# A change to a kernel

A Trainium2 kernel in Tile. Each change is traced through the code before it is run; then its result is given, and at the end why.

## The inputs

From the reference program:

~~~python
D_MODEL = 1024
BATCH = 1
SEQ = 512
DEPTH = 2
HEAD_DIM = 64
ROPE_THETA = 10000.0
NORM_EPS = 1e-6
BLOCK = 128
A_HEADS = 6
IDX_HEADS = 8
IDX_DIM = 64
TOPK_MAX = 256
B_GROUPS = ((128, 1), (512, 4), (2048, 16))
B_HEADS_PER_GROUP = 4
B_HEADS = B_HEADS_PER_GROUP * len(B_GROUPS)
C_HEADS = 8
C_KV_HEADS = 2
C_WINDOW = 128
N_BRANCHES = 3
D_FF = 4 * D_MODEL
IN_WIDTHS = (A_HEADS * HEAD_DIM, HEAD_DIM, HEAD_DIM,
             IDX_HEADS * IDX_DIM, IDX_DIM, IDX_HEADS,
             B_HEADS * HEAD_DIM, B_HEADS * HEAD_DIM, B_HEADS * HEAD_DIM,
             C_HEADS * HEAD_DIM, C_KV_HEADS * HEAD_DIM, C_KV_HEADS * HEAD_DIM,
             N_BRANCHES * D_MODEL)
IN_WIDTH = sum(IN_WIDTHS)
kernel_name = "hybrid_gated_dsa_dilated_sinkswa"
_drawn_inputs = setup_inputs
def setup_inputs(seed: int = 0) -> dict:
    key = jax.random.key(seed)
    ks = jax.random.split(key, 15)
    def normal(k, shape, scale):
        return jax.random.normal(k, shape, jnp.float32) * scale
    def gain(k, shape):
        return 1.0 + 0.05 * jax.random.normal(k, shape, jnp.float32)
    x = normal(ks[0], (BATCH, SEQ, D_MODEL), 1.0)
    positions = jnp.tile(jnp.arange(SEQ, dtype=jnp.int32)[None, :], (BATCH, 1))
    return {
        "x": x,
        "positions": positions,
        "attn_norm": gain(ks[1], (DEPTH, D_MODEL)),
        "w_in": normal(ks[2], (DEPTH, D_MODEL, IN_WIDTH), D_MODEL ** -0.5),
        "idx_k_norm": gain(ks[3], (DEPTH, IDX_DIM)),
        "sinks": normal(ks[4], (DEPTH, C_HEADS), 0.5),
        "w_a": normal(ks[5], (DEPTH, A_HEADS * HEAD_DIM, D_MODEL), (A_HEADS * HEAD_DIM) ** -0.5),
        "w_b": normal(ks[6], (DEPTH, B_HEADS_PER_GROUP * HEAD_DIM, D_MODEL), (B_HEADS_PER_GROUP * HEAD_DIM) ** -0.5),
        "w_c": normal(ks[7], (DEPTH, C_HEADS * HEAD_DIM, D_MODEL), (C_HEADS * HEAD_DIM) ** -0.5),
        "w_o": normal(ks[8], (DEPTH, D_MODEL, D_MODEL), D_MODEL ** -0.5),
        "mlp_norm": gain(ks[9], (DEPTH, D_MODEL)),
        "w_up": normal(ks[10], (DEPTH, D_MODEL, D_FF), D_MODEL ** -0.5),
        "w_down": normal(ks[11], (DEPTH, D_FF, D_MODEL), D_FF ** -0.5),
        "final_norm": gain(ks[12], (D_MODEL,)),
    }
def setup_inputs(seed=0):
    import zlib
    import numpy as np
    out = dict(_drawn_inputs(seed))
    spreads = {}
    factors = {'idx_k_norm': 3.559, 'sinks': 8.0}
    for name, (base, spread) in spreads.items():
        noise = np.random.default_rng([zlib.crc32(name.encode()), seed]).standard_normal(out[name].shape)
        drawn = base * np.exp(spread * noise) if base else spread * noise
        out[name] = __import__('jax').numpy.asarray(drawn.astype(out[name].dtype))
    for name, factor in factors.items():
        out[name] = (out[name] * factor).astype(out[name].dtype)
    return out
~~~

## The kernel

This version passes the check below.

~~~python
import math
from fractions import Fraction
from contextlib import ExitStack
from itertools import chain
import numpy as np
import concourse.bacc as _bacc
import concourse.bass as bass
import concourse.tile as tile
from concourse import mybir
from concourse._compat import with_exitstack
from concourse.bass_utils import run_bass_kernel_spmd
from concourse.masks import make_identity
F32 = mybir.dt.float32
F32R = mybir.dt.float32r
BF16 = mybir.dt.bfloat16
I32 = mybir.dt.int32
AF = mybir.ActivationFunctionType
ALU = mybir.AluOpType
P = 128
T = 512
NT = 4
D = 1024
NK = 8
HD = 64
DEPTH = 2
EPS = 1e-6
NEG = -1.0e30
TAKEN = -3.0e38
TOPK = 128
SC = 0.125
OFF_A, OFF_IQ, OFF_IK = 0, 512, 1024
OFF_BQ, OFF_BK, OFF_BV = 1096, 1864, 2632
OFF_CQ, OFF_CK = 3400, 3912
OFF_G = 4168
def f32(ap):
    return ap.bitcast(F32)
class Trunk:
    def __init__(self, ctx, tc, ins, out, dbg=None):
        self.tc, self.nc, self.ins, self.out = tc, tc.nc, ins, out
        self.dbg = dbg or {}
        pool = lambda n, **kw: ctx.enter_context(tc.tile_pool(name=n, **kw))
        self.cp = pool("cp", bufs=1)
        self.sb = pool("sb", bufs=2)
        self.ps = pool("ps", bufs=2, space=bass.MemoryType.PSUM)
        self.dr = pool("dr", bufs=1, space=bass.MemoryType.DRAM)
        self.n = 0
    def uid(self, s):
        self.n += 1
        return f"{s}_{self.n}"
    BUFS = dict(a=17, raw=2, hi=5, lo=5, t=6, sg=4, pt=3, lg=3, st=24, mb=3)
    def st(self, shape, tag, dt=F32, bufs=None):
        return self.sb.tile(shape, dt, tag=tag, name=self.uid(tag), bufs=bufs or self.BUFS[tag])
    def arena(self, shape, dt=F32R):
        return self.st(shape, "a", dt)
    def psum(self, shape, tag):
        return self.ps.tile(shape, F32, tag=tag, name=self.uid("ps" + tag),
                            bufs=dict(g=3, l=2, t=2, o=1)[tag])
    def dump(self, name, ap):
        if name in self.dbg:
            self.nc.sync.dma_start(self.dbg[name], ap)
    def consts(self):
        nc, cp = self.nc, self.cp
        self.ident = cp.tile([P, P], F32, name="ident")
        make_identity(nc, self.ident)
        w = self.st([P, 4, P], "t")
        nc.gpsimd.memset(w, 0.0)
        le, gt, ge, d16 = (w[:, i, :] for i in range(4))
        tri = lambda o, pat, cm, base: nc.gpsimd.affine_select(
            out=o, in_=o, pattern=[[pat, P]], compare_op=ALU.is_ge, fill=NEG,
            base=base, channel_multiplier=cm)
        tri(le, -1, 1, 0)
        tri(gt, 1, -1, -1)
        tri(ge, 1, -1, 0)
        it = self.st([P, P], "t", I32)
        nc.gpsimd.iota(it, pattern=[[-1, P]], base=P, channel_multiplier=1)
        nc.vector.tensor_scalar(it, it, 3, None, op0=ALU.bitwise_and)
        nc.vector.tensor_copy(d16, it)
        nc.vector.tensor_scalar(d16, d16, 0.5, NEG, op0=ALU.is_gt, op1=ALU.mult)
        tri(d16, -1, 1, 0)
        self.m_le = cp.tile([P, P], BF16, name="m_le")
        nc.vector.tensor_copy(self.m_le, le)
        self.m_c = cp.tile([P, 2, P], BF16, name="m_c")
        self.m_b0 = cp.tile([P, 2, P], BF16, name="m_b0")
        self.m_b1 = cp.tile([P, 2, P], BF16, name="m_b1")
        for m, x, y in ((self.m_c, gt, le), (self.m_b0, ge, le), (self.m_b1, le, d16)):
            nc.vector.tensor_copy(m[:, 0, :], x)
            nc.vector.tensor_copy(m[:, 1, :], y)
        self.mhalf = cp.tile([P, 1], F32, name="mhalf")
        nc.gpsimd.memset(self.mhalf, -0.5)
        sel = cp.tile([4, 2, P], F32, name="sel")
        nc.gpsimd.memset(sel, 1.0)
        for pr in range(2):
            s2 = sel[:, pr, :]
            nc.gpsimd.affine_select(out=s2, in_=s2, pattern=[[1, P]], compare_op=ALU.is_ge,
                                    fill=0.0, base=pr * P, channel_multiplier=-64)
            nc.gpsimd.affine_select(out=s2, in_=s2, pattern=[[-1, P]], compare_op=ALU.is_ge,
                                    fill=0.0, base=63 - pr * P, channel_multiplier=64)
        self.sel = cp.tile([4, 2, P], F32R, name="selr")
        nc.vector.tensor_copy(self.sel, sel)
    def rope_tables(self):
        nc, cp = self.nc, self.cp
        pos = cp.tile([P, NT], I32, name="pos")
        nc.sync.dma_start(pos, self.ins["positions"].rearrange("o (b p) -> p (o b)", p=P))
        posf = cp.tile([P, NT], F32, name="posf")
        nc.vector.tensor_copy(posf, pos)
        inv = cp.tile([P, 32], F32, name="inv")
        vals = (10000.0 ** (-np.arange(32) / 32)).astype(np.float32)
        for i in range(32):
            nc.gpsimd.memset(inv[:, i : i + 1], float(vals[i]))
        n = NT * 32
        ft = lambda: self.st([P, n], "t")
        v = nc.vector
        ang = self.arena([P, n], F32)
        for b in range(NT):
            v.tensor_scalar(ang[:, b * 32 : b * 32 + 32], inv, posf[:, b : b + 1], None, op0=ALU.mult)
        whole = self.arena([P, n], I32)
        v.tensor_copy(whole, ang)
        wf = self.arena([P, n], F32)
        v.tensor_copy(wf, whole)
        s3 = self.arena([P, n], F32)
        v.tensor_tensor(s3, ang, wf, op=ALU.subtract)
        v.tensor_scalar(s3, s3, float(np.float32(1 / (2 * math.pi))), None, op0=ALU.mult)
        s1 = self.arena([P, n], F32)
        s2 = self.arena([P, n], F32)
        inv2pi = Fraction(INV_2PI_NUM, 1 << 160)
        for j in range(4):
            c = (inv2pi * (1 << (8 * j))) % 1
            c1 = Fraction(int(c * (1 << 12)), 1 << 12)
            c2 = Fraction(int((c - c1) * (1 << 24)), 1 << 24)
            c3 = c - c1 - c2
            pi = self.st([P, n], "t", I32)
            if j == 0:
                v.tensor_scalar(pi, whole, 255, None, op0=ALU.bitwise_and)
            elif j < 3:
                v.tensor_scalar(pi, whole, 8 * j, 255, op0=ALU.arith_shift_right, op1=ALU.bitwise_and)
            else:
                v.tensor_scalar(pi, whole, 24, None, op0=ALU.arith_shift_right)
            pf = ft()
            v.tensor_copy(pf, pi)
            if j == 0:
                v.tensor_scalar(s1, pf, float(c1), None, op0=ALU.mult)
                v.tensor_scalar(s2, pf, float(c2), None, op0=ALU.mult)
            else:
                v.scalar_tensor_tensor(s1, pf, float(c1), s1, op0=ALU.mult, op1=ALU.add)
                v.scalar_tensor_tensor(s2, pf, float(c2), s2, op0=ALU.mult, op1=ALU.add)
            v.scalar_tensor_tensor(s3, pf, float(c3), s3, op0=ALU.mult, op1=ALU.add)
        def frac(x):
            xi = self.st([P, n], "t", I32)
            v.tensor_copy(xi, x)
            xf = ft()
            v.tensor_copy(xf, xi)
            v.tensor_tensor(x, x, xf, op=ALU.subtract)
        def wrap(x):
            g = ft()
            v.tensor_scalar(g, x, 0.5, None, op0=ALU.is_gt)
            v.tensor_tensor(x, x, g, op=ALU.subtract)
            g = ft()
            v.tensor_scalar(g, x, -0.5, None, op0=ALU.is_lt)
            v.tensor_tensor(x, x, g, op=ALU.add)
        frac(s1)
        wrap(s1)
        v.tensor_tensor(s2, s2, s3, op=ALU.add)
        v.tensor_tensor(s1, s1, s2, op=ALU.add)
        wrap(s1)
        self.cos = cp.tile([P, NT, 64], F32, name="cos")
        self.sin = cp.tile([P, NT, 64], F32, name="sin")
        two_pi = float(np.nextafter(np.float32(2 * math.pi), np.float32(0)))
        s1v = s1.rearrange("p (b d) -> p b d", d=32)
        nc.scalar.activation(self.sin[:, :, 32:64], s1v, AF.Sin, scale=two_pi)
        nc.vector.tensor_scalar(self.sin[:, :, 0:32], self.sin[:, :, 32:64], -1.0, None, op0=ALU.mult)
        v.tensor_scalar(s1, s1, 0.25, None, op0=ALU.add)
        wrap(s1)
        for h in range(2):
            nc.scalar.activation(self.cos[:, :, h * 32 : h * 32 + 32], s1v, AF.Sin, scale=two_pi)
    def norm(self, h, gb):
        nc = self.nc
        ss = self.st([P, 1], "st")
        junk = self.arena([P, D], F32)
        nc.scalar.activation(junk, h, AF.Square, accum_out=ss)
        ms = self.st([P, 1], "st")
        nc.vector.tensor_scalar(ms, ss, 1.0 / D, EPS, op0=ALU.mult, op1=ALU.add)
        rs = self.st([P, 1], "st")
        nc.gpsimd.tensor_tensor(rs, ms, self.mhalf, op=ALU.pow)
        u = junk
        nc.vector.scalar_tensor_tensor(u, h, rs, gb, op0=ALU.mult, op1=ALU.mult)
        return u
    def gain(self, ap):
        gb = self.arena([P, D], F32)
        self.nc.sync.dma_start(gb, ap.partition_broadcast(P))
        return gb
    def norm_T(self, h, gb, tb, uT):
        nc = self.nc
        u = self.norm(h, gb)
        for half in range(2):
            ps = self.psum([P, 4, P], "t")
            for i in range(4):
                k = half * 4 + i
                nc.tensor.transpose(ps[:, i, :], u[:, k * P : (k + 1) * P], self.ident)
            hi = uT["hi"][:, half * 4 : half * 4 + 4, tb * P : (tb + 1) * P]
            lo = uT["lo"][:, half * 4 : half * 4 + 4, tb * P : (tb + 1) * P]
            nc.scalar.copy(hi, ps)
            nc.vector.tensor_tensor(lo, ps, f32(hi), op=ALU.subtract)
    def load(self, parts, width):
        nc = self.nc
        raw = self.st([P, 1024], "raw")
        for dst, src in parts:
            nc.sync.dma_start(dst(raw), src)
        hi = self.st([P, 1024], "hi", F32R)
        lo = self.st([P, 1024], "lo", F32R)
        nc.scalar.copy(hi[:, :width], raw[:, :width])
        nc.vector.tensor_tensor(lo[:, :width], raw[:, :width], f32(hi[:, :width]), op=ALU.subtract)
        return hi, lo
    def load_chunk(self, w, k0, nk, cols):
        n = sum(c for _, c in cols)
        out = []
        for k in range(k0, k0 + nk, 2):
            parts = []
            off = 0
            for c0, c in cols:
                def dst(raw, off=off, c=c):
                    return raw[:, : 2 * n].rearrange("p (k n) -> p k n", k=2)[:, :, off : off + c]
                parts.append((dst, w[k * P : (k + 2) * P, c0 : c0 + c].rearrange("(k p) n -> p k n", p=P)))
                off += c
            hi, lo = self.load(parts, 2 * n)
            for i in range(2):
                out.append((hi[:, i * n : (i + 1) * n], lo[:, i * n : (i + 1) * n]))
        return out
    def mm3(self, out, lhs, rhs, start, stop):
        nc = self.nc
        (lh, ll), (rh, rl) = lhs, rhs
        nc.tensor.matmul(out, lh, rh, start=start, stop=False)
        nc.tensor.matmul(out, lh, rl, start=False, stop=False)
        nc.tensor.matmul(out, ll, rh, start=False, stop=stop)
    def gemm_tok(self, uT, w, cols, tbs, evac):
        n = sum(c for _, c in cols)
        wk = self.load_chunk(w, 0, NK, cols)
        for tb in tbs:
            ps = self.psum([P, T], "g")
            for k in range(NK):
                lhs = tuple(uT[x][:, k, tb * P : (tb + 1) * P] for x in ("hi", "lo"))
                self.mm3(ps[:, :n], lhs, wk[k], k == 0, k == NK - 1)
            evac(tb, ps)
            yield
    def rope(self, src, tb, nh, dup=1):
        nc = self.nc
        x = src.rearrange("p (h two d) -> p h two d", two=2, d=32)
        c = self.cos[:, tb : tb + 1, :].to_broadcast([P, nh, 64])
        s = self.sin[:, tb : tb + 1, :].rearrange("p o (two d) -> p o two d", two=2).to_broadcast([P, nh, 2, 32])
        t1 = self.st([P, T], "t")
        t2 = self.st([P, T], "t")
        v1 = t1[:, : nh * 64].rearrange("p (h d) -> p h d", d=64)
        v2 = t2[:, : nh * 64].rearrange("p (h two d) -> p h two d", two=2, d=32)
        nc.vector.tensor_tensor(v1, src.rearrange("p (h d) -> p h d", d=64), c, op=ALU.mult)
        nc.vector.tensor_tensor(v2, x[:, :, ::-1, :], s, op=ALU.mult)
        v2 = t2[:, : nh * 64].rearrange("p (h d) -> p h d", d=64)
        if dup == 1:
            nc.vector.tensor_tensor(v1, v1, v2, op=ALU.add)
            return t1
        o = self.st([P, T], "t")
        ov = o[:, : nh * dup * 64].rearrange("p (h e d) -> p h e d", e=dup, d=64)
        nc.vector.tensor_tensor(
            ov, v1.unsqueeze(2).to_broadcast([P, nh, dup, 64]),
            v2.unsqueeze(2).to_broadcast([P, nh, dup, 64]), op=ALU.add)
        return o
    def transposes(self, src, n):
        ps = self.psum([P, 4, P], "t")
        for i in range(n):
            self.nc.tensor.transpose(ps[:, i, :], src[:, i * P : (i + 1) * P], self.ident)
        return ps
    def stack_q(self, roped, nh):
        nc = self.nc
        q = self.arena([P, 8, P])[:, :nh, :]
        np_ = nh // 2
        ps = self.transposes(roped, np_)
        for e in range(2):
            src = ps[e * 64 : e * 64 + 64, :np_, :]
            hi = q[0:64, e::2, :]
            nc.scalar.copy(hi, src)
            nc.vector.tensor_tensor(q[64:128, e::2, :], src, f32(hi), op=ALU.subtract)
        return q
    def dup_k(self, roped, n, tb, dst):
        nc = self.nc
        ps = self.transposes(roped, n)
        for i in range(n):
            hi = dst[i][:, 0, tb * P : (tb + 1) * P]
            nc.scalar.copy(hi, ps[:, i, :])
            nc.vector.tensor_tensor(dst[i][:, 1, tb * P : (tb + 1) * P], ps[:, i, :], f32(hi), op=ALU.subtract)
    def stack_v(self, src, dst):
        nc = self.nc
        nc.scalar.copy(dst[:, 0:64], src)
        nc.vector.tensor_tensor(dst[:, 64:128], src, f32(dst[:, 0:64]), op=ALU.subtract)
    def qk(self, out, q, k, c0, n):
        nc = self.nc
        nc.tensor.matmul(out, q, k[:, 0, c0 : c0 + n], start=True, stop=False)
        nc.tensor.matmul(out, q, k[:, 1, c0 : c0 + n], start=False, stop=True)
    def softmax(self, ps_list, masks, n, init=None, sink=None, normalize=True):
        nc = self.nc
        nh = len(ps_list)
        lg = self.st([P, 1024], "lg")
        nm = self.st([P, 4], "st")
        den = self.st([P, 4], "st")
        for i, ps in enumerate(ps_list):
            li = lg[:, i * n : (i + 1) * n]
            nc.vector.tensor_tensor_reduce(
                out=li, in0=ps, in1=masks[i], scale=-SC, scalar=init[i] if init else 3.0e38,
                op0=ALU.add, op1=ALU.min, accum_out=nm[:, i : i + 1])
        for i in range(nh):
            li = lg[:, i * n : (i + 1) * n]
            nc.scalar.activation(li, li, AF.Exp, bias=nm[:, i : i + 1], scale=-1.0, accum_out=den[:, i : i + 1])
        if sink is not None:
            es = self.st([P, 4], "st")
            nc.vector.tensor_tensor(es[:, :nh], sink, nm[:, :nh], op=ALU.add)
            nc.scalar.activation(es[:, :nh], es[:, :nh], AF.Exp)
            nc.vector.tensor_tensor(den[:, :nh], den[:, :nh], es[:, :nh], op=ALU.add)
        if normalize:
            rd = self.st([P, 4], "st")
            nc.vector.reciprocal(rd[:, :nh], den[:, :nh])
            for i in range(nh):
                li = lg[:, i * n : (i + 1) * n]
                nc.vector.tensor_scalar(li, li, rd[:, i : i + 1], None, op0=ALU.mult)
        return lg, nm, den
    def split_pt(self, ps, n):
        nc = self.nc
        pt = self.st([P, 2, T], "pt", F32R)
        nc.scalar.copy(pt[:, 0, :n], ps)
        nc.vector.tensor_tensor(pt[:, 1, :n], ps, f32(pt[:, 0, :n]), op=ALU.subtract)
        return pt
    def av_shared(self, pts, vs, n):
        nc = self.nc
        ps = self.psum([P, T], "o")
        for i, (pt, v) in enumerate(zip(pts, vs)):
            nc.tensor.matmul(ps[:, :n], v, pt[:, 0, :n], start=i == 0, stop=False)
            nc.tensor.matmul(ps[:, :n], v, pt[:, 1, :n], start=False, stop=i == len(pts) - 1)
        return ps
    def put_o(self, ps, heads, qb, oT):
        nc = self.nc
        n = len(heads) * P
        t = self.st([P, T], "t")
        nc.scalar.copy(t[0:64, :n], ps[64:128, :n])
        for i, hd in enumerate(heads):
            o = oT(hd // 2)[(hd % 2) * 64 : (hd % 2) * 64 + 64, qb * P : (qb + 1) * P]
            nc.vector.tensor_tensor(o, ps[0:64, i * P : (i + 1) * P], t[0:64, i * P : (i + 1) * P], op=ALU.add)
    def idx_project(self, uT, w):
        self.iq = {}
        def ev(tb, ps):
            self.iq[tb] = self.stack_q(self.rope(ps, tb, 8), 8)
        yield from self.gemm_tok(uT, w, [(OFF_IQ, 512)], range(1, NT), ev)
    def small_project(self, uT, w, l):
        nc = self.nc
        self.ikd = self.arena([P, 2, T])
        self.ckd = [self.arena([P, 2, T]) for _ in range(2)]
        self.cv = self.arena([P, NT, 2, P])
        self.iw = {}
        def ev(tb, ps):
            sq = self.st([P, 64], "st64", bufs=4)
            ss = self.st([P, 1], "st")
            nc.scalar.activation(sq, ps[:, 0:64], AF.Square, accum_out=ss)
            ms = self.st([P, 1], "st")
            nc.vector.tensor_scalar(ms, ss, 1.0 / HD, EPS, op0=ALU.mult, op1=ALU.add)
            rs = self.st([P, 1], "st")
            nc.gpsimd.tensor_tensor(rs, ms, self.mhalf, op=ALU.pow)
            ikn = self.st([P, 64], "st64", bufs=4)
            nc.vector.scalar_tensor_tensor(ikn, ps[:, 0:64], rs, self.ikg[l], op0=ALU.mult, op1=ALU.mult)
            iw = self.st([P, 8], "iw", bufs=8)
            nc.vector.tensor_scalar(iw, ps[:, 64:72], float(np.float32(8 ** -0.5)), None, op0=ALU.mult)
            self.iw[tb] = iw
            self.dup_k(self.rope(ikn, tb, 1, dup=2), 1, tb, [self.ikd])
            self.dup_k(self.rope(ps[:, 72:200], tb, 2, dup=2), 2, tb, self.ckd)
            for g in range(2):
                self.stack_v(ps[:, 200 + 64 * g : 264 + 64 * g], self.cv[:, tb, g, :])
        yield from self.gemm_tok(uT, w, [(OFF_IK, 72), (OFF_CK, 256)], range(NT), ev)
    def idx_score(self):
        nc = self.nc
        self.score = {}
        a2, a1 = self.arena([P, D], F32), self.arena([P, D], F32)
        accs = {3: a2[:, 0:T], 2: a1[:, 0:T], 1: a2[:, T:D]}
        for qb in (3, 2, 1):
            n = (qb + 1) * P
            acc = accs[qb]
            for h in range(8):
                ps = self.psum([P, T], "l")
                self.qk(ps[:, :n], self.iq[qb][:, h, :], self.ikd, 0, n)
                rel = self.st([P, T], "t")
                nc.scalar.activation(rel[:, :n], ps[:, :n], AF.Relu, scale=SC)
                wcol = self.iw[qb][:, h : h + 1]
                if h == 0:
                    nc.vector.tensor_scalar(acc[:, :n], rel[:, :n], wcol, None, op0=ALU.mult)
                else:
                    nc.vector.scalar_tensor_tensor(acc[:, :n], rel[:, :n], wcol, acc[:, :n], op0=ALU.mult, op1=ALU.add)
                yield
            dg = acc[:, qb * P : n]
            nc.vector.tensor_tensor(dg, dg, self.m_le, op=ALU.add)
            self.score[qb] = acc
            self.dump(f"score{qb}", acc)
            yield
    def topk(self):
        nc = self.nc
        self.mask_a = {0: self.m_le}
        for qb in (1, 2, 3):
            n = (qb + 1) * P
            acc = self.score[qb]
            for r in range(TOPK // 8):
                m8 = self.st([P, 8], "m8", bufs=4)
                nc.vector.max(out=m8, in_=acc[:, :n])
                nc.vector.match_replace(out=acc[:, :n], in_to_replace=m8, in_values=acc[:, :n], imm_value=TAKEN)
                yield
            mb = self.st([P, T], "mb", BF16)
            nc.vector.tensor_scalar(mb[:, :n], acc[:, :n], -2.0e38, NEG, op0=ALU.is_gt, op1=ALU.mult)
            self.mask_a[qb] = mb
            yield
    def a_project(self, uT, w):
        self.aq = {}
        self.akd = self.arena([P, 2, T])
        self.av = self.arena([P, NT, P])
        def ev(tb, ps):
            self.stack_v(ps[:, 448:512], self.av[:, tb, :])
            r = self.rope(ps[:, :448], tb, 7)
            self.aq[tb] = self.stack_q(r, 6)
            k2 = self.st([P, T], "t")
            self.nc.vector.tensor_copy(
                k2[:, :P].rearrange("p (e d) -> p e d", e=2),
                r[:, 384:448].unsqueeze(1).to_broadcast([P, 2, 64]))
            self.dup_k(k2, 1, tb, [self.akd])
        yield from self.gemm_tok(uT, w, [(OFF_A, 512)], range(NT), ev)
    def a_attend(self):
        nc = self.nc
        self.oA = [self.arena([P, 2, T], F32), self.arena([P, 2, T], F32)]
        oT = lambda p: self.oA[p // 2][:, p % 2, :]
        for qb in range(NT):
            n = (qb + 1) * P
            for h0 in (0, 3):
                lgs = []
                for hs in ((h0, h0 + 1), (h0 + 2,)):
                    pss = []
                    for h in hs:
                        ps = self.psum([P, T], "l")
                        self.qk(ps[:, :n], self.aq[qb][:, h, :], self.akd, 0, n)
                        pss.append(ps[:, :n])
                    lg, _, _ = self.softmax(pss, [self.mask_a[qb][:, :n]] * len(hs), n)
                    lgs += [lg[:, i * n : (i + 1) * n] for i in range(len(hs))]
                    yield
                pts = []
                for sb in range(qb + 1):
                    ps = self.psum([P, 4, P], "t")
                    for i in range(3):
                        nc.tensor.transpose(ps[:, i, :], lgs[i][:, sb * P : (sb + 1) * P], self.ident)
                    pts.append(self.split_pt(ps.rearrange("p h q -> p (h q)")[:, : 3 * P], 3 * P))
                    yield
                ps = self.av_shared(pts, [self.av[:, sb, :] for sb in range(qb + 1)], 3 * P)
                self.put_o(ps, [h0, h0 + 1, h0 + 2], qb, oT)
                yield
    def c_project(self, uT, w):
        self.cq = {}
        def ev(tb, ps):
            self.cq[tb] = self.stack_q(self.rope(ps, tb, 8), 8)
        yield from self.gemm_tok(uT, w, [(OFF_CQ, 512)], range(NT), ev)
    def c_attend(self, l):
        nc = self.nc
        self.oC = [self.arena([P, 2, T], F32), self.arena([P, 2, T], F32)]
        oT = lambda p: self.oC[p // 2][:, p % 2, :]
        for qb in range(NT):
            b0 = max(qb - 1, 0)
            nb = qb - b0 + 1
            n = nb * P
            mask = self.m_c.rearrange("p b c -> p (b c)")[:, 2 * P - n :]
            for g in range(2):
                pss = []
                for i in range(4):
                    if i % 2 == 0:
                        ps = self.psum([P, T], "l")
                    o = ps[:, (i % 2) * 256 : (i % 2) * 256 + n]
                    self.qk(o, self.cq[qb][:, 4 * g + i, :], self.ckd[g], b0 * P, n)
                    pss.append(o)
                lg, _, _ = self.softmax(
                    pss, [mask] * 4, n,
                    init=[self.nsink[l][:, 4 * g + i : 4 * g + i + 1] for i in range(4)],
                    sink=self.sink[l][:, 4 * g : 4 * g + 4])
                yield
                pts = []
                for sb in range(nb):
                    ps = self.psum([P, 4, P], "t")
                    for i in range(4):
                        nc.tensor.transpose(ps[:, i, :], lg[:, i * n + sb * P : i * n + (sb + 1) * P], self.ident)
                    pts.append(self.split_pt(ps.rearrange("p h q -> p (h q)"), T))
                    yield
                ps = self.av_shared(pts, [self.cv[:, b0 + sb, g, :] for sb in range(nb)], T)
                self.put_o(ps, [4 * g + i for i in range(4)], qb, oT)
                yield
    def b_alloc(self):
        self.stat_n = self.st([P, 2, NT, 4], "bst", bufs=6)
        self.stat_c = self.st([P, 2, NT, 4], "bst", bufs=6)
    def b_project(self, uT, w, pr):
        nc = self.nc
        res = {}
        for which, off in (("q", OFF_BQ), ("k", OFF_BK), ("v", OFF_BV)):
            cols = [(off + g * 256 + pr * P, P) for g in range(3)]
            if which != "v":
                dst = [self.arena([P, 2, T]) for _ in range(3)]
                res[which] = dst
                def ev(tb, ps, dst=dst):
                    r = self.rope(ps[:, :384], tb, 6)
                    pt = self.transposes(r, 3)
                    s = slice(tb * P, (tb + 1) * P)
                    nc.scalar.copy(dst[0][:, 0, s], pt[:, 0, :])
                    nc.vector.tensor_tensor(dst[0][:, 1, s], pt[:, 0, :], f32(dst[0][:, 0, s]), op=ALU.subtract)
                    for g in (1, 2):
                        src = pt[:, g, :].rearrange("p (j r) -> p r j", r=4)
                        hi, lo = (dst[g][:, x, :].rearrange("p (r j) -> p r j", r=4)[:, :, tb * 32 : tb * 32 + 32]
                                  for x in (0, 1))
                        nc.scalar.copy(hi, src)
                        nc.vector.tensor_tensor(lo, src, f32(hi), op=ALU.subtract)
            else:
                v0 = self.arena([P, 2, NT, P])
                raw = self.arena([P, NT, 256], F32)
                res["v0"] = v0
                def ev(tb, ps, v0=v0, raw=raw):
                    nc.scalar.copy(v0[:, 0, tb, :], ps[:, 0:P])
                    nc.vector.tensor_tensor(v0[:, 1, tb, :], ps[:, 0:P], f32(v0[:, 0, tb, :]), op=ALU.subtract)
                    t = self.st([P, T], "t")
                    nc.scalar.copy(t[:, :256], ps[:, P:384])
                    nc.sync.dma_start(raw[tb * 32 : tb * 32 + 32, :, :], t[:, :256])
            yield from self.gemm_tok(uT, w, cols, range(NT), ev)
        vh = self.arena([P, NT, 256])
        vl = self.arena([P, NT, 256])
        nc.scalar.copy(vh, raw)
        nc.vector.tensor_tensor(vl, raw, f32(vh), op=ALU.subtract)
        res["v1"] = (vh, vl)
        self.b[pr] = res
        yield
    def b_attend(self, pr):
        nc = self.nc
        r = self.b[pr]
        ob = self.arena([P, 2, T], F32)
        o0, o1 = ob[:, 0, :], ob[:, 1, :]
        self.ob[pr] = (o0, o1)
        for e in range(2):
            j = 2 * pr + e
            ep = slice(e * 64, e * 64 + 64)
            q = lambda g, s: tuple(r["q"][g][ep, x, s] for x in (0, 1))
            k = lambda g, s: tuple(r["k"][g][ep, x, s] for x in (0, 1))
            for kind in range(2):
                po = self.psum([P, T], "o")
                for b2 in range(2):
                    pss, masks, nbs = [], [], []
                    ps = self.psum([P, T], "l")
                    for i in range(2):
                        b = 2 * b2 + i
                        s = slice(b * P, (b + 1) * P)
                        if kind == 0:
                            b0 = max(b - 1, 0)
                            n = (b - b0 + 1) * P
                            o = ps[:, i * 256 : i * 256 + n]
                            self.mm3(o, q(0, s), k(0, slice(b0 * P, (b + 1) * P)), True, True)
                            m = self.m_b0
                        else:
                            n = 256
                            o = ps[:, i * 256 : i * 256 + n]
                            for g in (1, 2):
                                self.mm3(o[:, (g - 1) * P : g * P], q(g, s), k(g, s), True, True)
                            m = self.m_b1
                        pss.append(o)
                        masks.append(m.rearrange("p b c -> p (b c)")[:, 256 - n :])
                        nbs.append(n // P)
                    st = self.stat_n if kind == 0 else self.stat_c
                    lg = self.st([P, 1024], "lg")
                    for i in range(2):
                        b = 2 * b2 + i
                        li = lg[:, i * 256 : i * 256 + nbs[i] * P]
                        nc.vector.tensor_tensor_reduce(
                            out=li, in0=pss[i], in1=masks[i], scale=-SC, scalar=3.0e38,
                            op0=ALU.add, op1=ALU.min, accum_out=st[:, 0, b, j : j + 1])
                    for i in range(2):
                        b = 2 * b2 + i
                        li = lg[:, i * 256 : i * 256 + nbs[i] * P]
                        nc.scalar.activation(li, li, AF.Exp, bias=st[:, 0, b, j : j + 1], scale=-1.0,
                                             accum_out=st[:, 1, b, j : j + 1])
                    yield
                    pt = self.psum([P, 4, P], "t")
                    c = 0
                    where = []
                    for i in range(2):
                        for x in range(nbs[i]):
                            nc.tensor.transpose(pt[:, c, :], lg[:, i * 256 + x * P : i * 256 + (x + 1) * P], self.ident)
                            where.append((i, x, c))
                            c += 1
                    pp = self.split_pt(pt.rearrange("p h q -> p (h q)")[:, : c * P], c * P)
                    yield
                    for i, x, c in where:
                        b = 2 * b2 + i
                        s = slice(b * P, (b + 1) * P)
                        if kind == 0:
                            kb = b - nbs[i] + 1 + x
                            v = tuple(r["v0"][:, y, kb, e * 64 : e * 64 + 64] for y in (0, 1))
                        else:
                            v = tuple(vv[:, b, x * P + e * 64 : x * P + e * 64 + 64] for vv in r["v1"])
                        rhs = tuple(pp[:, y, c * P : (c + 1) * P] for y in (0, 1))
                        self.mm3(po[0:64, s], v, rhs, x == 0, x == nbs[i] - 1)
                    yield
                nc.scalar.copy((o0, o1)[kind][ep, :], po[0:64, :])
                yield
    def b_merge(self):
        nc = self.nc
        v = nc.vector
        cn = self.st([P, 2, NT, 4], "bst", bufs=6)
        for b in range(NT):
            src = self.stat_c[b * 32 : b * 32 + 32, :, :, :].rearrange("p s r j -> p r s j")
            t = self.st([32, NT, 2, 4], "bt", bufs=4)
            v.tensor_copy(t, src)
            nc.sync.dma_start(cn[:, :, b, :], t)
        nm0, d0 = self.stat_n[:, 0], self.stat_n[:, 1]
        nm1, d1 = cn[:, 0], cn[:, 1]
        s16 = lambda: self.st([P, NT, 4], "s16", bufs=12)
        nM = s16()
        v.tensor_tensor(nM, nm0, nm1, op=ALU.min)
        es = []
        for nm in (nm0, nm1):
            e = s16()
            v.tensor_tensor(e, nM, nm, op=ALU.subtract)
            nc.scalar.activation(e, e, AF.Exp)
            es.append(e)
        a, b_ = s16(), s16()
        v.tensor_tensor(a, es[0], d0, op=ALU.mult)
        v.tensor_tensor(b_, es[1], d1, op=ALU.mult)
        v.tensor_tensor(a, a, b_, op=ALU.add)
        rd = s16()
        v.reciprocal(rd, a)
        rows = []
        for e in es:
            v.tensor_tensor(e, e, rd, op=ALU.mult)
            ps = self.psum([P, 4, P], "t")
            for b in range(NT):
                nc.tensor.transpose(ps[0:4, b, :], e[:, b, :], self.ident)
            w = self.st([P, 2, T], "pt", F32R)[0:4]
            pf = ps.rearrange("p b q -> p (b q)")[0:4, :]
            nc.scalar.copy(w[:, 0, :], pf)
            v.tensor_tensor(w[:, 1, :], pf, f32(w[:, 0, :]), op=ALU.subtract)
            rows.append(w)
        yield
        self.oB = self.arena([P, 2, T], F32)
        for pr in range(2):
            o0, o1 = self.ob[pr]
            bc = []
            for w in rows:
                ps = self.psum([P, T], "l")
                nc.tensor.matmul(ps, self.sel[:, pr, :], w[:, 0, :], start=True, stop=False)
                nc.tensor.matmul(ps, self.sel[:, pr, :], w[:, 1, :], start=False, stop=True)
                bc.append(ps)
            t = self.st([P, T], "t")
            v.tensor_tensor(t, o0, bc[0], op=ALU.mult)
            t2 = self.st([P, T], "t")
            v.tensor_tensor(t2.rearrange("p (j r) -> p j r", r=4),
                            bc[1].rearrange("p (j r) -> p j r", r=4),
                            o1.rearrange("p (r j) -> p j r", r=4), op=ALU.mult)
            v.tensor_tensor(self.oB[:, pr, :], t, t2, op=ALU.add)
            yield
    def split_o(self):
        nc = self.nc
        self.dump("oA0", self.oA[0]); self.dump("oA1", self.oA[1])
        self.dump("oB", self.oB)
        self.dump("oC0", self.oC[0]); self.dump("oC1", self.oC[1])
        out = []
        for t, n in ((self.oA[0], 2), (self.oA[1], 1), (self.oB, 2), (self.oC[0], 2), (self.oC[1], 2)):
            for i in range(n):
                s = self.arena([P, 2, T])
                nc.scalar.copy(s[:, 0, :], t[:, i, :])
                nc.vector.tensor_tensor(s[:, 1, :], t[:, i, :], f32(s[:, 0, :]), op=ALU.subtract)
                out.append((s[:, 0, :], s[:, 1, :]))
        self.os = (out[0:3], out[3:5], out[5:9])
    def gates(self, uT, w, f, sgs):
        nc = self.nc
        wk = self.load_chunk(w, 0, NK, [(OFF_G + i * D + f * P, P) for i in range(3)])
        for i in range(3):
            ps = self.psum([P, T], "g")
            for k in range(NK):
                lhs = tuple(x[:, i * P : (i + 1) * P] for x in wk[k])
                self.mm3(ps, lhs, (uT["hi"][:, k, :], uT["lo"][:, k, :]), k == 0, k == NK - 1)
            sg = self.st([P, T], "sg")
            nc.scalar.activation(sg, ps, AF.Tanh, scale=0.5)
            d = self.dr.tile([P, T], F32, name=self.uid("sgd"))
            nc.sync.dma_start(d, sg)
            sgs.append(d)
            yield
    def branches(self, l, f, sgs):
        nc = self.nc
        ins = self.ins
        wa, wb, wc = ins["w_a"][l], ins["w_b"][l], ins["w_c"][l]
        fs = slice(f * P, (f + 1) * P)
        kk = lambda w: w[:, fs].rearrange("(k p) n -> p k n", p=P)
        v3 = lambda raw, a, n: raw[:, a * P : (a + n) * P].rearrange("p (k n) -> p k n", n=P)
        h1 = self.load([(lambda r: v3(r, 0, 3), kk(wa)), (lambda r: v3(r, 3, 2), kk(wb))], 5 * P)
        h2 = self.load([(lambda r: v3(r, 0, 4), kk(wc))], 4 * P)
        sgd, sgs = sgs, []
        for d in sgd:
            t = self.st([P, T], "sg")
            nc.sync.dma_start(t, d)
            sgs.append(t)
        for i, (ws, a, os_) in enumerate(((h1, 0, self.os[0]), (h1, 3, self.os[1]), (h2, 0, self.os[2]))):
            ps = self.psum([P, T], "g")
            for k, o in enumerate(os_):
                lhs = tuple(x[:, (a + k) * P : (a + k + 1) * P] for x in ws)
                self.mm3(ps, lhs, o, k == 0, k == len(os_) - 1)
            nc.vector.scalar_tensor_tensor(sgs[i], sgs[i], 1.0, ps, op0=ALU.add, op1=ALU.mult)
            if i:
                nc.vector.tensor_tensor(sgs[0], sgs[0], sgs[i], op=ALU.add)
        m = self.arena([P, 2, T])
        nc.scalar.activation(m[:, 0, :], sgs[0], AF.Copy, scale=0.5)
        nc.vector.scalar_tensor_tensor(m[:, 1, :], sgs[0], 0.5, f32(m[:, 0, :]), op0=ALU.mult, op1=ALU.subtract)
        self.m.append((m[:, 0, :], m[:, 1, :]))
        yield
    def out_project(self, l, done):
        nc = self.nc
        for c in range(2):
            wk = self.load_chunk(self.ins["w_o"][l], 0, NK, [(c * T, T)])
            for tb in range(NT):
                s = slice(tb * P, (tb + 1) * P)
                ps = self.psum([P, T], "g")
                for k in range(NK):
                    self.mm3(ps, tuple(x[:, s] for x in self.m[k]), wk[k], k == 0, k == NK - 1)
                hc = self.h[tb][:, c * T : (c + 1) * T]
                nc.vector.tensor_tensor(hc, hc, ps, op=ALU.add)
                if c == 1:
                    done(tb)
                yield
    def mlp(self, l, uT, done):
        nc = self.nc
        acts = {}
        def up(c):
            wk = self.load_chunk(self.ins["w_up"][l], 0, NK, [(c * T, T)])
            for i in range(4):
                ps = self.psum([P, T], "g")
                for k in range(NK):
                    lhs = tuple(x[:, i * P : (i + 1) * P] for x in wk[k])
                    self.mm3(ps, lhs, (uT["hi"][:, k, :], uT["lo"][:, k, :]), k == 0, k == NK - 1)
                r = self.st([P, T], "t")
                nc.scalar.activation(r, ps, AF.Relu)
                nc.scalar.activation(r, r, AF.Square)
                a = self.arena([P, 2, T])
                nc.scalar.copy(a[:, 0, :], r)
                nc.vector.tensor_tensor(a[:, 1, :], r, f32(a[:, 0, :]), op=ALU.subtract)
                acts[c * 4 + i] = (a[:, 0, :], a[:, 1, :])
                yield
        def down(qd):
            for c in range(2):
                wk = self.load_chunk(self.ins["w_down"][l], qd * NK, NK, [(c * T, T)])
                for tb in range(NT):
                    s = slice(tb * P, (tb + 1) * P)
                    ps = self.psum([P, T], "g")
                    for k in range(NK):
                        self.mm3(ps, tuple(x[:, s] for x in acts[qd * NK + k]), wk[k], k == 0, k == NK - 1)
                    hc = self.h[tb][:, c * T : (c + 1) * T]
                    nc.vector.tensor_tensor(hc, hc, ps, op=ALU.add)
                    if c == 1 and qd == 3:
                        done(tb)
                    yield
        for qd in range(4):
            yield from up(2 * qd)
            yield from up(2 * qd + 1)
            yield from down(qd)
    def new_uT(self):
        return {x: self.sb.tile([P, NK, T], F32R, tag="uT" + x, name=self.uid("uT"), bufs=1) for x in ("hi", "lo")}
    def params(self):
        nc, cp = self.nc, self.cp
        self.ikg, self.sink, self.nsink = [], [], []
        for l in range(DEPTH):
            g = cp.tile([P, 64], F32, name=f"ikg{l}")
            nc.sync.dma_start(g, self.ins["idx_k_norm"][l].partition_broadcast(P))
            s = cp.tile([P, 8], F32, name=f"sink{l}")
            nc.sync.dma_start(s, self.ins["sinks"][l].partition_broadcast(P))
            ns = cp.tile([P, 8], F32, name=f"nsink{l}")
            nc.vector.tensor_scalar(ns, s, -1.0, None, op0=ALU.mult)
            self.ikg.append(g)
            self.sink.append(s)
            self.nsink.append(ns)
def run(gen):
    for _ in gen:
        pass
def weave(main, fill, ratio):
    acc = 0.0
    for _ in fill:
        acc += ratio
        while acc >= 1.0:
            acc -= 1.0
            if next(main, StopIteration) is StopIteration:
                acc = -1e9
    run(main)
def spread(main, fill, n_main):
    fl = list(fill) if not hasattr(fill, "__next__") else fill
    for _ in main:
        for _ in range(n_main):
            next(fl, None)
    run(fl)
def build(tr):
    nc, ins = tr.nc, tr.ins
    tr.consts()
    tr.params()
    tr.rope_tables()
    x = ins["x"]
    gb = tr.gain(ins["attn_norm"][0])
    uT = tr.new_uT()
    for tb in range(NT):
        h = tr.arena([P, D], F32)
        nc.sync.dma_start(h, x[0, tb * P : (tb + 1) * P, :])
        tr.norm_T(h, gb, tb, uT)
    hd = [x[0, tb * P : (tb + 1) * P, :] for tb in range(NT)]
    for l in range(DEPTH):
        w = ins["w_in"][l]
        tr.b, tr.ob, tr.m = {}, {}, []
        tr.b_alloc()
        sgs = [[] for _ in range(NK)]
        gt = chain(*[tr.gates(uT, w, f, sgs[f]) for f in range(NK)])
        run(tr.idx_project(uT, w))
        run(tr.small_project(uT, w, l))
        run(tr.idx_score())
        tk = tr.topk()
        spread(tr.c_project(uT, w), tk, 3)
        run(tr.c_attend(l))
        run(tr.a_project(uT, w))
        run(tr.b_project(uT, w, 0))
        run(tr.a_attend())
        run(tr.b_attend(0))
        run(tr.b_project(uT, w, 1))
        run(tr.b_attend(1))
        run(tr.b_merge())
        tr.split_o()
        run(gt)
        for f in range(NK):
            run(tr.branches(l, f, sgs[f]))
        gb = tr.gain(ins["mlp_norm"][l])
        uT = tr.new_uT()
        tr.h = []
        for tb in range(NT):
            h = tr.arena([P, D], F32)
            nc.sync.dma_start(h, hd[tb])
            tr.h.append(h)
        run(tr.out_project(l, lambda tb: tr.norm_T(tr.h[tb], gb, tb, uT)))
        if l + 1 < DEPTH:
            gb2 = tr.gain(ins["attn_norm"][l + 1])
            uT2 = tr.new_uT()
            hd = [tr.dr.tile([P, D], F32, name=f"h_{l}_{tb}") for tb in range(NT)]
            def done(tb):
                tr.norm_T(tr.h[tb], gb2, tb, uT2)
                nc.sync.dma_start(hd[tb], tr.h[tb])
        else:
            gb2 = tr.gain(ins["final_norm"])
            uT2 = None
            def done(tb):
                u = tr.norm(tr.h[tb], gb2)
                nc.sync.dma_start(tr.out[0, tb * P : (tb + 1) * P, :], u)
        run(tr.mlp(l, uT, done))
        uT = uT2
INV_2PI_NUM = 232605209918111709774537830547806037080859518310
@with_exitstack
def tile_trunk(ctx: ExitStack, tc: tile.TileContext, *args, dbg=None):
    ins = dict(zip(_INS, args[:-1]))
    build(Trunk(ctx, tc, ins, args[-1], dbg))
_INS = ["x", "positions", "attn_norm", "w_in", "idx_k_norm", "sinks", "w_a", "w_b", "w_c", "w_o",
        "mlp_norm", "w_up", "w_down", "final_norm"]
_OUT = (1, T, D)
def kernel(**inputs):
    nc = _bacc.Bacc("TRN2", target_bir_lowering=False, num_devices=1)
    arrays, args = {}, []
    for name in _INS:
        a = np.ascontiguousarray(inputs[name])
        arrays[f"in_{name}_dram"] = a
        args.append(nc.dram_tensor(f"in_{name}_dram", a.shape, mybir.dt.from_np(a.dtype), kind="ExternalInput").ap())
    out = nc.dram_tensor("out_0_dram", _OUT, F32, kind="ExternalOutput").ap()
    with tile.TileContext(nc) as tc:
        tile_trunk(tc, *args, out)
    if not nc.is_finalized():
        nc.finalize()
    r = run_bass_kernel_spmd(nc, [arrays], core_ids=[0])
    return r.results[0]["out_0_dram"]
~~~

## The check

Each version is built for the chip and then run in the instruction-level simulator with its race detector on. The run must end, and the outputs must be finite and agree with the reference within bounds. A version can fail by a data race, a semaphore race, a deadlock, NaN or inf, wrong values, a read of memory that it has not written, or a refusal by the build. The simulator fills memory that was never written with NaN and refuses most reads of bytes that still belong to an earlier tile. Tile gives a tile its slot at its first write; tiles of one tag take their slots in the order in which the code first writes them, while other ready work may be reordered; a deadlock over slots is found when the kernel is built.

## Change 1, to the kernel above

~~~diff
--- before.py
+++ after.py
@@ -200,7 +200,7 @@
             lo = uT["lo"][:, half * 4 : half * 4 + 4, tb * P : (tb + 1) * P]
             nc.scalar.copy(hi, ps)
             nc.vector.tensor_tensor(lo, ps, f32(hi), op=ALU.subtract)
-    def load(self, parts, width):
+    def load(self, parts, width, lo_eng=None):
         nc = self.nc
         raw = self.st([P, 1024], "raw")
         for dst, src in parts:
@@ -208,9 +208,9 @@
         hi = self.st([P, 1024], "hi", F32R)
         lo = self.st([P, 1024], "lo", F32R)
         nc.scalar.copy(hi[:, :width], raw[:, :width])
-        nc.vector.tensor_tensor(lo[:, :width], raw[:, :width], f32(hi[:, :width]), op=ALU.subtract)
+        (lo_eng or nc.vector).tensor_tensor(lo[:, :width], raw[:, :width], f32(hi[:, :width]), op=ALU.subtract)
         return hi, lo
-    def load_chunk(self, w, k0, nk, cols):
+    def load_chunk(self, w, k0, nk, cols, lo_eng=None):
         n = sum(c for _, c in cols)
         out = []
         for k in range(k0, k0 + nk, 2):
@@ -221,7 +221,7 @@
                     return raw[:, : 2 * n].rearrange("p (k n) -> p k n", k=2)[:, :, off : off + c]
                 parts.append((dst, w[k * P : (k + 2) * P, c0 : c0 + c].rearrange("(k p) n -> p k n", p=P)))
                 off += c
-            hi, lo = self.load(parts, 2 * n)
+            hi, lo = self.load(parts, 2 * n, lo_eng)
             for i in range(2):
                 out.append((hi[:, i * n : (i + 1) * n], lo[:, i * n : (i + 1) * n]))
         return out
@@ -254,7 +254,7 @@
         nc.vector.tensor_tensor(v2, x[:, :, ::-1, :], s, op=ALU.mult)
         v2 = t2[:, : nh * 64].rearrange("p (h d) -> p h d", d=64)
         if dup == 1:
-            nc.vector.tensor_tensor(v1, v1, v2, op=ALU.add)
+            nc.gpsimd.tensor_tensor(v1, v1, v2, op=ALU.add)
             return t1
         o = self.st([P, T], "t")
         ov = o[:, : nh * dup * 64].rearrange("p (h e d) -> p h e d", e=dup, d=64)
@@ -668,7 +668,7 @@
         self.os = (out[0:3], out[3:5], out[5:9])
     def gates(self, uT, w, f, sgs):
         nc = self.nc
-        wk = self.load_chunk(w, 0, NK, [(OFF_G + i * D + f * P, P) for i in range(3)])
+        wk = self.load_chunk(w, 0, NK, [(OFF_G + i * D + f * P, P) for i in range(3)], nc.gpsimd)
         for i in range(3):
             ps = self.psum([P, T], "g")
             for k in range(NK):
@@ -774,21 +774,10 @@
 def run(gen):
     for _ in gen:
         pass
-def weave(main, fill, ratio):
-    acc = 0.0
-    for _ in fill:
-        acc += ratio
-        while acc >= 1.0:
-            acc -= 1.0
-            if next(main, StopIteration) is StopIteration:
-                acc = -1e9
-    run(main)
-def spread(main, fill, n_main):
-    fl = list(fill) if not hasattr(fill, "__next__") else fill
-    for _ in main:
-        for _ in range(n_main):
-            next(fl, None)
-    run(fl)
+def merge(*streams):
+    order = sorted(((i + 0.5) / n, j) for j, (_, n) in enumerate(streams) for i in range(n))
+    for _, j in order:
+        next(streams[j][0], None)
 def build(tr):
     nc, ins = tr.nc, tr.ins
     tr.consts()
@@ -810,19 +799,19 @@
         gt = chain(*[tr.gates(uT, w, f, sgs[f]) for f in range(NK)])
         run(tr.idx_project(uT, w))
         run(tr.small_project(uT, w, l))
-        run(tr.idx_score())
+        merge((tr.idx_score(), 28), (tr.c_project(uT, w), 5))
         tk = tr.topk()
-        spread(tr.c_project(uT, w), tk, 3)
-        run(tr.c_attend(l))
+        merge((tr.c_attend(l), 31), (gt, 8), (tk, 16))
+        merge((tr.b_project(uT, w, 0), 14), (tk, 12), (gt, 2))
+        merge((tr.b_attend(0), 29), (tk, 23), (gt, 4))
+        run(tk)
+        merge((tr.b_project(uT, w, 1), 14))
+        merge((tr.b_attend(1), 29), (gt, 4))
+        run(tr.b_merge())
         run(tr.a_project(uT, w))
-        run(tr.b_project(uT, w, 0))
-        run(tr.a_attend())
-        run(tr.b_attend(0))
-        run(tr.b_project(uT, w, 1))
-        run(tr.b_attend(1))
-        run(tr.b_merge())
+        merge((tr.a_attend(), 45), (gt, 6))
+        run(gt)
         tr.split_o()
-        run(gt)
         for f in range(NK):
             run(tr.branches(l, f, sgs[f]))
         gb = tr.gain(ins["mlp_norm"][l])
~~~

### Trace

1. The diff in order.
   - `load`, `load_chunk`: a `lo_eng` argument selects the engine that writes `lo` (tag "lo", 5 slots), reading `raw` (2 slots) and `hi` (5 slots).
   - `rope`, `dup == 1`: the final add of `v1` and `v2` (tag "t", 6 slots) moves to GpSimd.
   - `gates`: passes `nc.gpsimd` for its weight chunk of width 384.
   - `weave` and `spread` go; `merge` sorts steps by `(i + 0.5) / n` and calls `next` on each generator.
   - `build`: `idx_score` is merged with `c_project`; `c_attend`, `b_project(0)` and `b_attend(0)` are merged with pieces of `tk` and `gt`; `b_merge` moves ahead of `a_project`; `a_attend` is merged with `gt`; `run(gt)` precedes `split_o`. This touches tags "a" (17), "hi"/"lo" (5), "mb" (3) and PSUM tags g=3, l=2, t=2, o=1.

2. Operand legality on GpSimd. The add in `rope` reads `t1` and `t2`, both SBUF; the PSUM source was consumed by the two VectorE multiplies. `lo` is formed from `raw` and `hi`, both SBUF. The Trainium skill's PSUM page bars GpSimd from PSUM only, and neither instruction has a PSUM operand. The cross-core staleness warning of the GPSIMD page concerns reading partitions another core wrote; both ops are partition-aligned elementwise, and Tile supplies cross-engine waits. Closed by `v1`, `v2` being views of `t1`, `t2`.

3. Do the counts in `merge` finish each generator?
   - `idx_score`: 3 blocks of 8+1 yields = 27, plus the final call = 28.
   - `c_project`: 4+1 = 5.
   - `c_attend`: 6+8+8+8 = 30, plus 1 = 31.
   - `b_project`: 3×4+1 = 13, plus 1 = 14.
   - `b_attend`: 4×7 = 28, plus 1 = 29.
   - `a_attend`: 2×(4+5+6+7) = 44, plus 1 = 45.
   - `tk`: 3×17 = 51 yields; 16+12+23 = 51, and `run(tk)` ends it.
   - `gt`: 8×3 = 24 yields; 8+2+4+4+6 = 24, and `run(gt)` ends it.

   All bodies run. `mask_a[1..3]` exist before `a_attend`, since `run(tk)` comes first. `self.score` is complete before `topk`, since the first merge exhausts `idx_score`.

4. Does tag "a" hold? After `small_project`: iq 3, ikd 1, ckd 2, cv 1 = 7. With `a2`, `a1` and four `cq`: 13. After scoring, iq and ikd leave: 9; `oC` makes 11. After `c_attend`: `oC` 2, `a1`, `a2` = 4. `b_project(0)` adds q 3, k 3, v0, raw, vh, vl: 14; raw leaves and `ob` enters: 14. After topk and `b_attend(0)`: 3. `b_project(1)`: 13. After `b_merge`: `oC` 2, `oB` = 3; a_project's 6 and `oA` 2 give 11. Seventeen slots suffice. The old order reached 18 at `vl`, but there `aq[0]` could be released by score matmuls of `a_attend` that need no new "a" tile, so that count is consistent with passing. Tag "mb" needs exactly its 3.

5. Do weight chunks still fit tags "hi" and "lo"? `load_chunk(w, 0, NK, cols)` loops k = 0, 2, 4, 6, so one chunk is 4 `hi` and 4 `lo` tiles of 5. Formerly each generator owning a chunk ran to its end before another chunk was loaded: gates ran alone, and `spread` mixed `c_project` only with `topk`, which loads nothing. Now `gates` keeps `wk` across its `yield`.
   - The `c_attend` merge takes 8 steps of `gt`. Steps 1-3 are f=0, steps 4-6 are f=1, step 7 loads f=2 and does i=0, step 8 does i=1.
   - f=2, i=2 remains. It reads `x[:, 2*P : 3*P]` of all eight `wk[k]`, hence all four `hi` and all four `lo` tiles. At entry to `b_project(0)` four of five slots are therefore held.

6. Where does gate f=2, i=2 fall? In `merge((b_project,14),(tk,12),(gt,2))`, the keys of `b_project` are 0.036, 0.107, 0.179, 0.25 and so on; those of `gt` are 0.25 and 0.75. The tie at 0.25 goes to stream 0, `b_project`. So the program order is: load q chunk, tb0, tb1, tb2, tb3, then gate f=2 i=2.

7. Can the q chunk be loaded before the gate's last matmuls? Q's first `hi` and `lo` take the fifth slots. They cover k=0 and k=1. Q's second `hi` needs a slot, and the only candidates are:
   - gate f=2's four tiles, released only after the matmuls of i=2;
   - q's own first tile, which all four tb's still read, so it cannot leave before tb3's matmul with k=1.

   Tile may reorder ready work, so the question is whether the gate's i=2 matmuls can run first.

8. They write a fresh `self.psum([P, T], "g")`. In tag "g" the order of first writes is f2 i0, f2 i1, q tb0, tb1, tb2, tb3, f2 i2. The first two drain through `nc.scalar.activation(sg, ps, AF.Tanh, scale=0.5)` and leave. q tb0, tb1 and tb2 can at most be started with k=0 and k=1, and then occupy all three slots of g. q tb3 must be written before f2 i2, and needs a slot. tb0's slot is released only after `ev` reads a completed sum, which requires k=2..7, hence q's second to fourth `hi`. Those wait for f2's `hi` tiles, which wait for f2 i2, which waits behind tb3 for a g slot. The cycle closes:
   q `hi[1]` ← release of gate f=2's `hi` ← gate i=2 matmuls ← g slot after tb3 ← release of tb0 ← q `hi[1]`.
   Even if tb0..tb2 are not started early, tb0 still precedes i=2 in the tag and cannot finish, and tb3 still has no slot. No schedule escapes.

9. Other places. After the `b_attend(0)` merge `gt` has made 14 steps: f=4 stands at i=1 done. `merge((tr.b_project(uT, w, 1), 14))` then loads chunks while f=4's third gate comes only in `b_attend(1)`: the same cycle, later. At `a_project` 18 steps are done, six whole gates, so no chunk is held there. The `idx_score` and `c_project` merge has only one owner of chunks and closes. `b_merge`'s two "pt" rows live only inside that generator, below 3 slots.

10. Weighing. GpSimd operands, step counts and the arena close. The split of `gates` f=2 over the start of `b_project(0)` demands 8 `hi` tiles from 5 slots, with the release behind a PSUM tag order that needs a fourth g tile. This is certain in layer 0 and should be found over slots when the kernel is built. The forecast is a deadlock.

Verdict before the run: it deadlocks (chance of passing: 4 in 100).

### Result

The version deadlocked.

~~~text
DeadlockException: Deadlock detected!
Tile hi_428_1934 (needed by I-1936, InstTensorCopy from kernel.py::210) is waiting for a slot of tag 'hi' of pool 'sb' (bufs=5); all of that tag's slots are held by hi_386_1755, hi_389_1763, hi_392_1771, hi_395_1779, hi_425_1926.
Tile raw_433_1946 (needed by I-1947, InstDMACopy from kernel.py::207) is waiting for a slot of tag 'raw' of pool 'sb' (bufs=2); all of that tag's slots are held by raw_427_1930, raw_430_1938.
Tile psg_451_2082 (needed by I-2083, InstMatmult from kernel.py::231) is waiting for a slot of tag 'g' of pool 'ps' (bufs=3); all of that tag's slots are held by psg_436_1954, psg_441_1996, psg_446_2039.
If the tiles on a line above must be live at the same time, raise bufs= for their tag or give some of them another tag.
  line 856, in kernel: with tile.TileContext(nc) as tc:
~~~

## Trying a fix

Steps 5 to 9 found it: hi_386, hi_389, hi_392 and hi_395 are gate f=2's chunk, hi_425 is q's first; psg_436, psg_441 and psg_446 are tb0 to tb2, and psg_451 is tb3. Whole gates must end before any b_project; step 9's second split is mended too.

~~~diff
--- before.py
+++ after.py
@@ -802,10 +802,10 @@
         merge((tr.idx_score(), 28), (tr.c_project(uT, w), 5))
         tk = tr.topk()
-        merge((tr.c_attend(l), 31), (gt, 8), (tk, 16))
-        merge((tr.b_project(uT, w, 0), 14), (tk, 12), (gt, 2))
-        merge((tr.b_attend(0), 29), (tk, 23), (gt, 4))
+        merge((tr.c_attend(l), 31), (gt, 9), (tk, 16))
+        merge((tr.b_project(uT, w, 0), 14), (tk, 12))
+        merge((tr.b_attend(0), 29), (tk, 23), (gt, 6))
         run(tk)
         merge((tr.b_project(uT, w, 1), 14))
-        merge((tr.b_attend(1), 29), (gt, 4))
+        merge((tr.b_attend(1), 29), (gt, 3))
         run(tr.b_merge())
         run(tr.a_project(uT, w))
~~~

Gate steps now total 9, 15, 18 and 24, all multiples of 3, so no gate chunk is open when b_project or a_project loads one. The attend streams merged with gates use neither "hi", "lo" nor "g". Arena and mask orders are unchanged; step 4 counted at most 14 of 17 "a" slots. What remains is a second fault that the deadlock hid, such as the GpSimd writes of float32r `lo`, which only now reach the simulator. That risk is small. Chance of passing: 88 in 100.

The patched version passed the check.

The run confirms that cutting `gt` after whole gates cures the deadlock for the check and that the `lo` writes on GpSimd pass there; the patched version was not run on a chip. It gives up overlapping gates with `b_project(0)`. No run tested the mending of step 9's second split alone. "Whole gates must end before any b_project" is too strong: a whole gate could also run between two of its chunks, say after q tb3 and before k loads.

## Why change 1 failed

The deciding rule comes from the check's statement: tiles of one tag are first written in code order, so a gate's releasing matmuls cannot pass those of a tile that stands earlier in tag "g" and cannot be started.

On a chip. The build stops while the instructions are being ordered, so no program exists and nothing reaches a chip.

The trace in hindsight. The forecast before the change ran was right, by the right cause. Steps 5 to 8 decided it, and they hold: step 5 found the held chunk, step 6 the tie at 0.25, and step 8 the `g` order. The message bears out step 8's chain.

The counts recheck: 28, 5, 31, 14, 29 and 45 calls, 51 `tk` yields and 24 `gt` yields.

Step 9's second fault, gate f=4 cut after 14 steps before `b_project(1)`, was never reported, since the build stopped at the first. The patched version lacks it: 15 steps are done there, five whole gates.

To carry over. When generators that hold a weight chunk across yields are interleaved by step counts, check that each cut before another chunk owner falls on a whole chunk; otherwise add up the held slots and see whether the releasing matmul stands behind a tile of its PSUM tag that cannot be started, or behind at least as many started but blocked tiles as that tag has slots.
